# A change to a kernel

A Trainium2 kernel in raw Bass. Each change is traced through the code before it is run; then its result is given, and at the end why.

## The inputs

From the reference program:

~~~python
D_MODEL = 1024
BATCH = 1
SEQ = 512
DEPTH = 2
N_MIXERS = 2
N_POOL_GROUPS = 4
POOL_GROUP = D_MODEL // N_POOL_GROUPS
POOL_WINDOWS = (2, 4, 8, 16)
N_HEADS = 16
QK_NOPE = 64
QK_ROPE = 32
V_HEAD = 64
Q_LORA = D_MODEL // 4
KV_LORA = D_MODEL // 8
ROPE_THETA = 10000.0
D_FF = 11 * D_MODEL // 4
Q_BLOCK = 128
EPS = 1e-6
N_MOD = 9
N_POOL_LAYERS = (DEPTH + 1) // 2
N_MLA_LAYERS = DEPTH // 2
ATTN_SCALE = (QK_NOPE + QK_ROPE) ** -0.5
HEAD_DIM = 64
SB_HEADS = 8
SB_WIDTH = SB_HEADS * HEAD_DIM
NSA_HEADS = 8
NSA_KV_HEADS = 2
NSA_GROUP = NSA_HEADS // NSA_KV_HEADS
NSA_WIDTH = NSA_HEADS * HEAD_DIM
NSA_KV_WIDTH = NSA_KV_HEADS * HEAD_DIM
NSA_BRANCHES = 3
CMP_LEN = 32
CMP_STRIDE = 16
CMP_HIDDEN = 256
SEL_BLOCK = 64
SEL_TOP_N = 8
WINDOW = 512
NORM_EPS = 1e-6
FORCED_BONUS = 1e4
NEG_INF = -1e30
N_IN = 4 * SB_WIDTH + NSA_WIDTH + 6 * NSA_KV_WIDTH + NSA_BRANCHES * NSA_HEADS + NSA_WIDTH + 2 * D_MODEL
_drawn_inputs = setup_inputs
def setup_inputs(seed=0):
    out = dict(first_inputs(seed))
    for name, value in second_inputs(seed + 1).items():
        if name != "x":
            out[name + "_2"] = value
    return out
def setup_inputs(seed=0):
    import zlib
    import numpy as np
    out = dict(_drawn_inputs(seed))
    spreads = {}
    factors = {'pool_b': 3.956,
     'mla_q_norm': 6.183,
     'norm_g_2': 8.0,
     'q_norm_g_2': 8.0,
     'k_norm_g_2': 8.0,
     'cmp_pe_2': 8.0,
     'cmp_b1_2': 8.0}
    for name, (base, spread) in spreads.items():
        noise = np.random.default_rng([zlib.crc32(name.encode()), seed]).standard_normal(out[name].shape)
        drawn = base * np.exp(spread * noise) if base else spread * noise
        out[name] = __import__('jax').numpy.asarray(drawn.astype(out[name].dtype))
    for name, factor in factors.items():
        out[name] = (out[name] * factor).astype(out[name].dtype)
    return out
~~~

## The kernel

This version passes the check below. Parts that the changes do not touch are left out, as marked.

~~~python
from contextlib import ExitStack
import numpy as np
import concourse.bass as bass
from concourse import mybir
ALU = mybir.AluOpType
ACT = mybir.ActivationFunctionType
AXX = mybir.AxisListType.X
F32 = mybir.dt.float32
F32R = mybir.dt.float32r
I32 = mybir.dt.int32
P = 128
D = 1024
# ... lines 13 to 54 left out
class Chain:
    def __init__(self, engine, sem):
        self.engine, self.sem, self.n = engine, sem, 0
    def link(self, instruction):
        instruction.then_inc(self.sem, 1)
        self.n += 1
    def sync(self):
        self.engine.wait_ge(self.sem, self.n)
    def step(self, instruction):
        self.link(instruction)
# ... lines 65 to 81 left out
def kernel_program(nc, stream, ada, xT, params, consts, constsr, pool_band, mla_rope, rope_cst,
                   pos, w2, held, out, NU):
    col = param_columns()
    with ExitStack() as ctx:
# ... lines 86 to 93 left out
        keys_hi = nc.alloc_sbuf_tensor_at("keys_hi", [P, 2, 2, S], F32R, offset=x_base)
        keys_lo = nc.alloc_sbuf_tensor_at("keys_lo", [P, 2, 2, S], F32R, offset=x_base + 16 * S)
# ... lines 96 to 186 left out
        x_held, x_back = sem("x_held"), sem("x_back")
# ... lines 188 to 494 left out
        def column_dve(dve, own_order, to, gains, index, weight=1.0):
# ... lines 496 to 524 left out
        def post_chunk_dve(dve, own_order, L, n, g, y):
# ... lines 526 to 542 left out
            else:
                own_order.step(product)
                added = dve.tensor_tensor(rstd[:], rstd[:], tb[:, 1], ALU.add)
                if L != "pool" and n < NC - 1:
                    own_order.link(added)
                    dve.wait_ge(sq_ready.sem, sq_ready.at(F) + 2 * n + 2)
                    own_order.link(dve.tensor_tensor(std[:], std[:], sq[:, 0], ALU.add))
# ... lines 550 to 597 left out
        def post_dve(dve, own_order, L, y, after, columns, shift, ahead):
# ... lines 599 to 613 left out
            def move(c):
                own_order.link(dve.tensor_tensor(ta[:, c % 2], y(c), psum[:, 6], ALU.mult))
# ... lines 616 to 1151 left out
        def pool_dve(dve, own_order, L):
            b, scale = col.at["pool_b"], col.at["pool_scale"]
            post_columns(dve, own_order, L)
            own_order.link(dve.tensor_tensor(pool_col[:, 0], bcol[:], par[:, scale:scale + NC], ALU.mult))
# ... lines 1156 to 1159 left out
            own_order.link(dve.tensor_tensor(band_lo[:, 0], band[:, 0, :, edges[0]],
# ... lines 1161 to 1638 left out
        def mla_dve(dve, order, L):
# ... lines 1640 to 1670 left out
            def by_cosine(r):
                dve.wait_ge(evac.sem, evac.at(("g", g + r)))
                dve.wait_ge(h_ready.sem, h_ready.at((L, "rot", r - 2 if r >= 2 else "k")))
                order.link(dve.tensor_tensor(tb[:, r % 2], rotary(r), mrope[:, 0], ALU.mult))
# ... lines 1675 to 2004 left out
        def sb_keys(pair):
            if pair < 2:
                return ka[:, pair, 0], ka[:, pair, 1]
            return keys_hi[:, :, pair % 2], keys_lo[:, :, pair % 2]
# ... lines 2009 to 2060 left out
        def sb_act(act, order, L):
            def exps(m):
                if m < 16:
# ... lines 2064 to 2066 left out
                    for src, to in sb_spans(L, m):
                        order.link(act.activation(sb_t[:, to], src, ACT.Abs))
                    order.sync()
                    order.link(act.activation(sb_t[:, sb_all(m)], sb_t[:, sb_all(m)], ACT.Exp, scale=-1.0))
# ... lines 2071 to 2074 left out
            def weigh(m):
# ... lines 2076 to 2079 left out
                for n, (src, to) in enumerate(spans):
                    op = act.activation(sb_w[:, to], src, ACT.Exp)
                    if n + 1 < len(spans):
                        order.link(op)
# ... lines 2084 to 2101 left out
        def sb_dve(dve, order, L):
            def softpluses(m):
# ... lines 2104 to 2106 left out
                for src, to in sb_spans(L, m):
                    order.link(dve.scalar_tensor_tensor(out=sb_t[:, to], in0=src, scalar=0.0,
# ... lines 2109 to 2113 left out
            def split_weights(m):
# ... lines 2115 to 2122 left out
                for n, span in enumerate(spans):
                    op = dve.tensor_tensor(weights_low(h, span), sb_w[:, span], wt_hi[h % 2][:, span].bitcast(F32),
                                           ALU.subtract)
                    if n + 1 < len(spans):
                        order.link(op)
# ... lines 2128 to 2151 left out
        def nsa_attention(l):
# ... lines 2153 to 2155 left out
            def run(pe, t, i, dst):
# ... lines 2157 to 2162 left out
                moving = ((keys_hi[:, side, b, 0:w], keys_lo[:, side, b, 0:w]) if b < 2 else
# ... lines 2164 to 2286 left out
            return run
        def item(n):
            return nf[:, n], rotated_q[:, n] if n < 4 else rotated_k[:, n - 4]
        def item_scaled(n):
            return tb[:, n % 2] if n < 4 else rotated_k[:, n - 4]
        def item_gain(l, n):
            if n < 4:
                return qgain[:]
            c = col.at["k_norm_2"] + 3 * l + (1, 2, 0)[n - 4]
            return par[:, c:c + 1]
        def item_act(act, l, n):
            L, g = ("hy", l), own[("hy", l), "gb"] + B_Q + n
            act.wait_ge(prod.sem, prod.at(("g", g)))
            if n >= 2:
                act.wait_ge(sums.sem, sums.at((L, "rot", n - 2)))
            act.activation(sq[:, n % 2], bank(g), ACT.Square)
            sq_ready.give(act.activation(item(n)[0], bank(g), ACT.Copy, scale=item_gain(l, n)), (L, "n", n))
        def item_pe(pe, L, n):
            pe.wait_ge(sq_ready.sem, sq_ready.at((L, "n", n)))
            pe.matmul(psum[0:2 * ITEMS, 7], halves[:, 10 - 2 * n:22 - 2 * n], sq[:, n % 2], start=(n == 0),
                      stop=(n == ITEMS - 1), skip_group_check=True)
            if n >= 2:
                pe.wait_ge(turned_in.sem, turned_in.at((L, n - 2)))
            sums.give(pe.matmul(psum[:, 4 + n % 2], crf[:, 1], item(n)[0], start=True, stop=True), (L, "rot", n))
        def item_cosine_dve(dve, l, n):
            L, g = ("hy", l), own[("hy", l), "gb"] + B_Q + n
            dve.wait_ge(sq_ready.sem, sq_ready.at((L, "n", n)))
            evac.give(dve.scalar_tensor_tensor(out=item(n)[1], in0=bank(g), scalar=item_gain(l, n), in1=rcos[:, 0:S],
                                               op0=ALU.mult, op1=ALU.mult), ("g", g))
        def item_sine_dve(dve, order, L, n):
            dve.wait_ge(sums.sem, sums.at((L, "rot", n)))
            turned_in.give(dve.tensor_tensor(tb[:, n % 2], psum[:, 4 + n % 2], rsin[:, 0:S], ALU.mult), (L, n))
            dve.wait_ge(turned_in.sem, turned_in.at((L, n)))
            order.link(dve.tensor_tensor(item(n)[1], item(n)[1], tb[:, n % 2], ALU.add))
        def roots_act(act, L):
            act.wait_ge(sums.sem, sums.at((L, "rot", ITEMS - 1)))
            std_ready.give(act.activation(std[0:2 * ITEMS], psum[0:2 * ITEMS, 7], ACT.Sqrt, scale=1.0 / 64,
                                          bias=eps[0:2 * ITEMS, 0:1]), (L, "n"))
        def inverses_act(act, L):
            act.wait_ge(rstd_ready.sem, rstd_ready.at((L, "n")))
            part_hi.give(act.activation(inv_hi[0:2 * ITEMS], rstd[0:2 * ITEMS], ACT.Copy), (L, "inv"))
        def inverses_dve(dve, L):
            dve.wait_ge(std_ready.sem, std_ready.at((L, "n")))
            rstd_ready.give(dve.reciprocal(rstd[0:2 * ITEMS], std[0:2 * ITEMS]), (L, "n"))
            dve.wait_ge(part_hi.sem, part_hi.at((L, "inv")))
            h_ready.give(dve.tensor_tensor(inv_lo[0:2 * ITEMS], rstd[0:2 * ITEMS],
                                           inv_hi[0:2 * ITEMS].bitcast(F32), ALU.subtract), (L, "inv"))
        def item_spread_pe(pe, L, n):
            if n >= 2:
                pe.wait_ge(scaled.sem, scaled.at((L, "rot", n - 2)))
            rows = pick[0:2 * ITEMS, P * n:P * n + P]
            pe.matmul(psum[:, 6 + n % 2], rows, inv_hi[0:2 * ITEMS], start=True, stop=False)
            spread.give(pe.matmul(psum[:, 6 + n % 2], rows, inv_lo[0:2 * ITEMS], start=False, stop=True),
                        (L, "n", n))
        def item_scale_dve(dve, order, L, n):
            if n in (2, 3):
                dve.wait_ge(h_ready.sem, h_ready.at((L, "rot", n - 2)))
                order.sync()
            dve.wait_ge(spread.sem, spread.at((L, "n", n)))
            scaled.give(dve.tensor_tensor(item_scaled(n), item(n)[1], psum[:, 6 + n % 2], ALU.mult), (L, "rot", n))
        SIDES = ((slice(0, 64), 0), (slice(64, 128), 1))
        OTHER = (slice(64, 128), slice(0, 64))
        def item_hi_act(act, L, n):
            act.wait_ge(scaled.sem, scaled.at((L, "rot", n)))
            for rows, side in SIDES:
                dst = (nq_first, nq_second)[side][rows, n] if n < 4 else keys_hi[rows, side, n - 4]
                op = act.activation(dst, item_scaled(n)[rows], ACT.Copy)
            part_hi.give(op, (L, "rot", n))
        def item_lo_dve(dve, order, L, n):
            dve.wait_ge(part_hi.sem, part_hi.at((L, "rot", n)))
            for rows, side in SIDES:
                src = item_scaled(n)[rows]
                if n < 4:
                    tile = (nq_first, nq_second)[side]
                    op = dve.tensor_tensor(tile[OTHER[side], n], src, tile[rows, n].bitcast(F32), ALU.subtract)
                    if side == 0:
                        order.link(op)
                    continue
                high = keys_hi[rows, side, n - 4].bitcast(F32)
                order.link(dve.tensor_copy(keys_hi[OTHER[side], side, n - 4], high))
# ... lines 2367 to 2377 stand in the diff
            act.wait_ge(evac.sem, evac.at(("g", own[L, "gb"] + G_W[0])))
            sq_ready.give(act.activation(sq[:, 0, 0:32], kcf[:], ACT.Square), (L, "n", 6))
        def key_root_act(act, L):
            act.wait_ge(sums.sem, sums.at((L, "n", 6)))
            std_ready.give(act.activation(std[:, 0:32], psum[:, 7, 0:32], ACT.Sqrt, scale=1.0 / 64,
                                          bias=eps[:, 0:1]), (L, "n", 6))
        def key_norm_pe(pe, L):
            pe.wait_ge(sq_ready.sem, sq_ready.at((L, "n", 6)))
            sums.give(pe.matmul(psum[:, 7, 0:32], crf[:, 0], sq[:, 0, 0:32], start=True, stop=True), (L, "n", 6))
        def key_rotate_pe(pe, L):
            pe.wait_ge(scaled.sem, scaled.at((L, "xn", 6)))
            sums.give(pe.matmul(psum[:, 6, 0:32], crf[:, 1], tb[:, 1, KEY["x"]], start=True, stop=True), (L, "rot", 6))
        def key_norm_dve(dve, l):
            L = ("hy", l)
            dve.wait_ge(std_ready.sem, std_ready.at((L, "n", 6)))
            rstd_ready.give(dve.reciprocal(rstd[:, 0:32], std[:, 0:32]), (L, "n", 6))
            dve.wait_ge(rstd_ready.sem, rstd_ready.at((L, "n", 6)))
            scaled.give(dve.scalar_tensor_tensor(out=tb[:, 1, KEY["x"]], in0=kcf[:], scalar=item_gain(l, 6),
                                                 in1=rstd[:, 0:32], op0=ALU.mult, op1=ALU.mult), (L, "xn", 6))
        def key_rotate_dve(dve, order, L):
            dst, scratch = tb[:, 1, KEY["turned"]], tb[:, 1, KEY["scratch"]]
            dve.wait_ge(scaled.sem, scaled.at((L, "xn", 6)))
            order.step(dve.tensor_tensor(dst, tb[:, 1, KEY["x"]], rcos[:, S:S + 32], ALU.mult))
            dve.wait_ge(sums.sem, sums.at((L, "rot", 6)))
            order.step(dve.tensor_tensor(scratch, psum[:, 6, 0:32], rsin[:, S:S + 32], ALU.mult))
            scaled.give(dve.tensor_tensor(dst, dst, scratch, ALU.add), (L, "rot", 6))
        def key_hi_act(act, L):
            act.wait_ge(scaled.sem, scaled.at((L, "rot", 6)))
            for rows, side in SIDES:
                op = act.activation(kc_hi[rows, side], tb[rows, 1, KEY["turned"]], ACT.Copy)
            part_hi.give(op, (L, "rot", 6))
        def key_lo_dve(dve, order, L):
            dve.wait_ge(part_hi.sem, part_hi.at((L, "rot", 6)))
            for rows, side in SIDES:
                src, high = tb[rows, 1, KEY["turned"]], kc_hi[rows, side].bitcast(F32)
                order.link(dve.tensor_copy(kc_hi[OTHER[side], side], high))
                order.link(dve.tensor_tensor(kc_lo[rows, side], src, high, ALU.subtract))
                op = dve.tensor_tensor(kc_lo[OTHER[side], side], src, high, ALU.subtract)
            h_ready.give(op, (L, "rot", 6))
        def hybrid_pe(pe, l):
            L = ("hy", l)
            attention = nsa_attention(l)
            u, g = own[L, "ua"], own[L, "ga"]
            if l == 1:
                full_pe(pe, L)
                spread_pe(pe, (L, "pre"), 5, 5)
            dense_first(pe, L, u, g, 4)
            for c in range(4, 8):
                dense(pe, u + c, g + c)
            natural_pe(pe, u + 8, g + 8, 2, S, 4)
            for c in range(4):
                dense(pe, u + 12 + c, g + 12 + c)
            if l == 0:
                pe.wait_ge(part_hi.sem, part_hi.at("crr"))
                pe.wait_ge(stage_loaded, own[L, "loaded0"])
            pe.wait_ge(evac.sem, evac.at(("g", g + 15)))
            sb_pe(pe, L)
            u, g = own[L, "ub"], own[L, "gb"]
            for p in range(8):
                dense(pe, u + p, g + p)
                if p > B_Q:
                    item_pe(pe, L, p - B_Q - 1)
            natural_pe(pe, u + B_N, g + G_N, 3, NAT2, 3,
                       between=lambda m: item_pe(pe, L, ITEMS - 1) if m == 1 else None)
            def hidden(kv, m):
                to = g + G_H[kv]
                if m == 0:
                    pe.wait_ge(h_ready.sem, h_ready.at((L, "f", kv)))
                    free_bank(pe, to)
                v = u + B_H[kv][m]
                pe.wait_ge(lo_ready, v + 1)
                ws = [tuple(w[:, v % RING, 256 * a:256 * a + 256] for w in (w_hi, w_lo)) for a in range(4)]
                fs = [tuple(f[:, 62 * (4 * m + a):62 * (4 * m + a) + 62] for f in ((f_hi, f_lo), (f1_hi, f1_lo))[kv])
                      for a in range(4)]
                mm = three_passes(pe, bank(to)[0:62, 0:256], fs, ws, first=(m == 0), last=(m == 3), skip=True)
                prod.give(mm, ("u", v))
            def transposed(kv):
                to = g + G_T[kv]
                free_bank(pe, to)
                pe.wait_ge(evac.sem, evac.at(("g", g + G_H[kv])))
# ... lines 2458 to 2529 left out
        def hybrid_act(act, order, l, before):
# ... lines 2531 to 2539 left out
            act.dma_start(held, X[:]).then_inc(x_held, 16)
# ... lines 2541 to 2547 left out
            for c in range(8):
# ... lines 2549 to 2552 left out
                if c == 6:
                    act.wait_ge(x_held, 16 * (l + 1))
                act.wait_ge(prod.sem, prod.at(("g", g + c)))
                for rows, side in SIDES:
# ... lines 2557 to 2629 left out
            item_hi_act(act, L, 3)
            high(16)
            item_hi_act(act, L, 4)
            high(17)
            item_hi_act(act, L, 5)
            high(18)
            gate_hidden(1)
            high(19)
            high(20)
            hidden_silu(0)
            high(21)
            high(22)
            gate_hidden(2)
            high(23)
            key_square_act(act, l)
            high(24)
            key_root_act(act, L)
            hidden_silu(1)
            gate_hidden(3)
            key_hi_act(act, L)
            act.wait_ge(prod.sem, prod.at(("g", g + G_W[1])))
            act.wait_ge(scaled.sem, scaled.at((L, "vc")))
            evac_hi.give(act.activation(vc_hi[0:NCMP, 0:3:2, :],
                                        bank(g + G_W[1])[0:NCMP, 0:P].rearrange("p (a n) -> p a n", a=2),
                                        ACT.Copy), g + G_W[1])
            softmax_act(act, L, attention, nsa_extra(L))
            act.dma_start(X[:], held).then_inc(x_back, 16)
            u = own[L, "uc"]
            for n in range(NC):
                if n % 2 == 0:
                    split_hi(act, u + n // 2 + LEAD)
                split_value_act(act, (L, "mg", n), sq[:, n % 2], mg_hi[:, n], 0.5)
            u = own[L, "ud"]
            preload(act, ACT.Sqrt)
            for n in range(NC):
                split_hi(act, u + n + LEAD)
        def tables_dve(dve, order, L):
            a, t = flat(ta, TAB), flat(pn, TAB)
            dve.wait_ge(stage_loaded, own[L, "loaded1"])
            order.step(dve.tensor_copy(a[:, 0:S], posi[:]))
            order.step(dve.tensor_reduce(t[:, 0:32], a[:, 0:S].rearrange("p (a b) -> p a b", b=16), AXX, ALU.add))
            order.link(dve.tensor_scalar(a[:, S + 31:S + 32], t[:, 31:32], 1.0 / 32, None, ALU.mult))
            order.step(dve.tensor_tensor(a[:, S:S + 31], t[:, 0:31], t[:, 1:32], ALU.add))
            order.step(dve.tensor_scalar(a[:, S:S + 31], a[:, S:S + 31], 1.0 / 32, None, ALU.mult))
            order.step(dve.tensor_scalar(a, a, rc[:, 0:1], None, ALU.mult))
            magic = 1.5 * 2 ** 23
            two_pi = 6.283185307179586
            c1 = 6.28125
            c2 = 2029.0 / 2 ** 20
            c3 = two_pi - c1 - c2
            for k in range(2):
                r = flat((tb, sq)[k], TAB)
                order.step(dve.tensor_scalar(t, a, 1 / two_pi, 0.25 * k, ALU.mult, ALU.add))
                order.step(dve.tensor_scalar(t, t, magic, None, ALU.add))
                order.step(dve.tensor_scalar(t, t, magic, None, ALU.subtract))
                order.step(dve.scalar_tensor_tensor(out=r, in0=t, scalar=-c1, in1=a, op0=ALU.mult, op1=ALU.add))
                order.step(dve.scalar_tensor_tensor(out=r, in0=t, scalar=-c2, in1=r, op0=ALU.mult, op1=ALU.add))
                order.step(dve.scalar_tensor_tensor(out=r, in0=t, scalar=-c3, in1=r, op0=ALU.mult, op1=ALU.add))
                if k:
                    order.step(dve.tensor_scalar(r, r, two_pi / 4, None, ALU.add))
                scaled.give(dve.tensor_scalar(r, r, 3.1415925, -3.1415925, ALU.min, ALU.max), (L, "angle", k))
            dve.wait_ge(value.sem, value.at((L, "trig", 1)))
            order.step(dve.tensor_scalar(rsin[:], rsin[:], rc[:, 1:2], None, ALU.mult))
        def hybrid_dve(dve, order, l):
            L = ("hy", l)
            attention = nsa_attention(l)
            ng = col.at["norm_g_2"] + 8 * l
            if l == 1:
                full_dve(dve, L)
                pre_dve(dve, L, par[:, ng:ng + 8])
            u, g = own[L, "ua"], own[L, "ga"]
            order.link(dve.memset(va_hi[:, :, :, 1, :].bitcast(F32), 0.0))
            order.step(dve.memset(va_lo[:, :, :, 1, :].bitcast(F32), 0.0))
            for c in range(8):
                split_lo(dve, u + c + LEAD)
                if c < 4:
                    rows, side = SIDES[c % 2]
                    if l == 0 and c == 2:
                        dve.wait_ge(part_hi.sem, part_hi.at("crr"))
                    order.link(dve.memset(ka[rows, :, 1 - c // 2, 1 - side].bitcast(F32), 0.0))
                    evac_split_dve(dve, g + c, ya_hi[:, c], ya_lo[:, c], 0.125)
                    continue
                if c == 6:
                    dve.wait_ge(x_held, 16 * (l + 1))
                dve.wait_ge(evac_hi.sem, evac_hi.at(g + c))
                hi, lo = sb_keys(c - 4)
                for rows, side in SIDES:
                    op = dve.tensor_tensor(lo[rows, side], bank(g + c)[rows], hi[rows, side].bitcast(F32), ALU.subtract)
# ... lines 2718 to 2724 stand in the diff
                    va_lo[:, t, :, 0:3:2, :], bank(g + 8 + t).rearrange("p (a b n) -> p a b n", a=4, b=2),
                    va_hi[:, t, :, 0:3:2, :].bitcast(F32), ALU.subtract), ("g", g + 8 + t))
            for c in range(4):
                split_lo(dve, u + 12 + c + LEAD)
                dve.wait_ge(prod.sem, prod.at(("g", g + 12 + c)))
                evac.give(dve.tensor_copy(za[:, c], bank(g + 12 + c)), ("g", g + 12 + c))
            sb_dve(dve, order, L)
            u, g = own[L, "ub"], own[L, "gb"]
            order.link(dve.memset(nv_hi[:, :, :, 1, :].bitcast(F32), 0.0))
            order.link(dve.memset(nv_lo[:, :, :, 1, :].bitcast(F32), 0.0))
            order.link(dve.memset(kcf[:], 0.0))
            order.link(dve.memset(vc_lo[:].bitcast(F32), 0.0))
            order.link(dve.memset(kc_hi[:].bitcast(F32), 0.0))
            order.link(dve.memset(kc_lo[:].bitcast(F32), 0.0))
            scaled.give(dve.memset(vc_hi[:].bitcast(F32), 0.0), (L, "vc"))
            order.step(dve.memset(halves[:], 0.0))
            order.link(dve.memset(halves[0:64, 10:11], 1.0))
            order.link(dve.memset(halves[64:128, 11:12], 1.0))
            c = col.at["q_norm_2"] + l
            order.link(dve.tensor_scalar(qgain[:], par[:, c:c + 1], 0.125, None, ALU.mult))
            order.sync()
            tables_dve(dve, order, L)
            for kv in range(2):
                dve.wait_ge(prod.sem, prod.at(("g", g + kv)))
                for side in range(2):
                    for odd in range(2):
                        op = dve.tensor_copy(zk[64 * odd:64 * odd + 64, kv, side],
                                             bank(g + kv)[64 * side:64 * side + 64, odd:S:2])
                        if side + odd < 2:
                            order.link(op)
                evac.give(op, ("g", g + kv))
            for kv in range(2):
                pe_col = col.at["cmp_pe"] + 32 * l + 16 * kv
                dve.wait_ge(evac.sem, evac.at(("g", g + kv)))
                for side in range(2):
                    for a in range(2):
                        blocks_of = zk[:, kv, side].rearrange("p (j b) -> p b j", b=8)[:, :, a:a + 31]
                        dst = f_sum[kv][:].rearrange("p (q s j) -> p q s j", q=16, s=2)[:, 8 * a:8 * a + 8, side]
                        op = dve.tensor_tensor(dst, blocks_of,
                                               par[:, pe_col + 8 * a:pe_col + 8 * a + 8].unsqueeze(2).broadcast_to((P, 8, 31)),
                                               ALU.add)
                        if side == 1 and a == 1:
                            scaled.give(op, (L, "f", kv))
                        else:
                            order.link(op)
            for kv in range(2):
                split_value_dve(dve, (L, "f", kv), f_sum[kv][:], (f_hi, f1_hi)[kv][:], (f_lo, f1_lo)[kv][:])
            for n in range(ITEMS):
                item_cosine_dve(dve, l, n)
                if n:
                    item_sine_dve(dve, order, L, n - 1)
            item_sine_dve(dve, order, L, ITEMS - 1)
            order.sync()
            inverses_dve(dve, L)
            for t in range(4):
                dve.wait_ge(evac_hi.sem, evac_hi.at(g + G_N + t))
                order.link(dve.tensor_tensor(
                    nv_lo[:, t, :, 0:3:2, :],
                    bank(g + G_N + t)[:, 0:256].rearrange("p (a b n) -> p a b n", a=2, b=2),
                    nv_hi[:, t, :, 0:3:2, :].bitcast(F32), ALU.subtract))
                evac.give(dve.tensor_copy(gt[:, t], bank(g + G_N + t)[:, 256:NAT2]), ("g", g + G_N + t))
            def gate_hidden(n):
                dve.wait_ge(prod.sem, prod.at(("g", g + G_Z[n])))
                evac.give(dve.tensor_copy(zb[:, n], bank(g + G_Z[n])), ("g", g + G_Z[n]))
            def scale_pair(first):
                for n in (first, first + 1):
                    item_scale_dve(dve, order, L, n)
                for n in (first, first + 1):
                    item_lo_dve(dve, order, L, n)
            def hidden_out(kv):
                dve.wait_ge(prod.sem, prod.at(("g", g + G_H[kv])))
                evac.give(dve.tensor_copy(tb[0:62, 0, 0:256], bank(g + G_H[kv])[0:62, 0:256]), ("g", g + G_H[kv]))
            def hidden_turned(kv):
                dve.wait_ge(prod.sem, prod.at(("g", g + G_T[kv])))
                evac.give(dve.tensor_copy(flat(hid, 124), bank(g + G_T[kv])[:, 0:124]), ("g", g + G_T[kv]))
            scale_pair(0)
            dve.wait_ge(value.sem, value.at((L, "gates")))
            for t in range(4):
                op = dve.tensor_scalar(gt[:, t, 0:8], gt[:, t, 0:8], rc[:, 2 + t:3 + t], None, ALU.mult)
                if t < 3:
                    order.link(op)
# ... lines 2806 to 3042 left out
def kernel(x, c, ada_w, ada_b, norm_g, ffn_w_in, ffn_w_out, pool_w, pool_b, pool_scale, mla_w_in,
# ... lines 3044 to 3101 left out
    held = nc.dram_tensor("x_held", (P, NC, S), F32, kind="Internal").ap()
# ... lines 3103 to 3105 left out
~~~

## The check

Each version is built for the chip and then run in the instruction-level simulator with its race detector on. The run must end, and the outputs must be finite and agree with the reference within bounds. A version can fail by a data race, a semaphore race, a deadlock, NaN or inf, wrong values, a read of memory that it has not written, or a refusal by the build. The simulator fills memory that was never written with NaN and refuses most reads of bytes that still belong to an earlier tile.

## Change 1, to the kernel above

~~~diff
--- before.py
+++ after.py
@@ -2367,11 +2367,6 @@
                 order.link(dve.tensor_tensor(keys_lo[rows, side, n - 4], src, high, ALU.subtract))
                 op = dve.tensor_tensor(keys_lo[OTHER[side], side, n - 4], src, high, ALU.subtract)
             h_ready.give(op, (L, "rot", n))
-        def key_zeros_dve(dve, order, l):
-            dve.wait_ge(x_held, 16 * (l + 1))
-            for rows, side in SIDES:
-                for tile in (keys_hi, keys_lo):
-                    order.link(dve.memset(tile[rows, 1 - side].bitcast(F32), 0.0))
         KEY = {"x": slice(0, 32), "turned": slice(32, 64), "scratch": slice(64, 96)}
         def key_square_act(act, l):
             L = ("hy", l)
@@ -2718,7 +2713,7 @@
                 evac.give(op, ("g", g + c))
             for m in range(4):
                 split_lo(dve, u + 8 + m + LEAD)
-            key_zeros_dve(dve, order, l)
+            dve.wait_ge(x_held, 16 * (l + 1))
             for t in range(4):
                 dve.wait_ge(evac_hi.sem, evac_hi.at(g + 8 + t))
                 evac.give(dve.tensor_tensor(
~~~

### Trace

1. The diff, hunk by hunk.
   - Hunk 1 deletes `key_zeros_dve`: a wait on `x_held` at 16(l+1), then four memsets, each linked to `order`, over `keys_hi` and `keys_lo` at `tile[rows, 1 - side]`.
   - Hunk 2 replaces the call in `hybrid_dve`, after `split_lo(dve, u + 8 + m + LEAD)`, with the bare wait `dve.wait_ge(x_held, 16 * (l + 1))`. No shape, bank, tag or allocation changes.

2. What the deleted memsets covered. `keys_hi` is `[P, 2, 2, S]`, indexed by row, side, block and column. With `SIDES = ((slice(0, 64), 0), (slice(64, 128), 1))`, the trips were:
   - side 0: `keys_hi[0:64, 1]`, then `keys_lo[0:64, 1]`;
   - side 1: `keys_hi[64:128, 0]`, then `keys_lo[64:128, 0]`.

   Each covers both blocks, 2·512 = 1024 elements per partition. Together they are the off-diagonal halves.

3. Does the wait or the count go wrong? `x_held` gets 16 per layer from `act.dma_start(held, X[:]).then_inc(x_held, 16)`: 16 at l=0 and 32 at l=1. DVE already waits for the same value at `if c == 6:`, so the new wait is met at once and has no deadlock in it. `Chain.link` raises `n` together with its increment, and `sync` waits for the current `n`. Four fewer links lower both by four, so no later `order.sync()` waits for a missing increment.

4. Who else writes those halves before the stick-breaking stage `sb_pe`? For c = 4..7 the key chunks go to `hi, lo = sb_keys(c - 4)`.
   - c = 4, 5: pairs 0 and 1, in `ka`.
   - c = 6: pair 2, `keys_hi[:, :, 0], keys_lo[:, :, 0]`.
   - c = 7: pair 3, block 1 of the same tensors.

   The DVE loop writes `lo[rows, side]`: `keys_lo[0:64, 0]`, then `keys_lo[64:128, 1]`. These are the diagonal halves only. The ACT loop has the same `for rows, side in SIDES` head; its body is left out, but DVE subtracts `hi[rows, side]` after `evac_hi`, so ACT's output includes that same diagonal half. No printed line writes `[rows, 1 - side]` before `sb_pe`.

5. Could the later item code be the writer? `item_lo_dve` does write `keys_hi[OTHER[side], side, n - 4]` and the matching `keys_lo`. For n = 4, 5 these are blocks 0 and 1, so every half is filled for the sliding and selected branches. But `item_scale_dve` and `item_lo_dve` come after `sb_dve(dve, order, L)` in `hybrid_dve`. The NSA reader is therefore safe without the zeros; the earlier stage gets nothing from it.

6. What do the halves hold instead? `keys_hi` sits at `x_base` and `keys_lo` at `x_base + 16 * S`. One such tensor is 2·2·512·4 = 8192 bytes = 16·S per partition. The two cover 32·S bytes, the size of an `NC`×`S` fp32 X (8 chunks). The DMA to `held` saves X before the overlay and `act.dma_start(X[:], held)` restores it afterwards. The halves thus still hold the residual stream's values: written and finite. A NaN from unwritten memory does not follow, and the remaining `x_held` wait still orders overlay writes after the save.

7. Does the stick-breaking stage read them? The body of `sb_pe` is left out. The printed evidence is the layout: `sb_keys` returns views of the same form for all pairs, `ka[:, pair, 0]` or `keys_hi[:, :, pair % 2]`, with all 128 partitions and a side axis. For pairs 0 and 1 the off-diagonal halves are still cleared by `order.link(dve.memset(ka[rows, :, 1 - c // 2, 1 - side].bitcast(F32), 0.0))`:
   - c = 0 and 1 clear the low part for the two row halves;
   - c = 2 and 3 clear the high part.

   Queries are evacuated whole as `ya_hi[:, c]`, two heads over 128 partitions. A side axis with a zeroed other half serves a 128-row contraction, where zeros cancel the other head's query. The Trainium skill's TensorE page gives a matmul as `lhsT.T @ rhs`, so nonzero rows 64..127 of side 0 add the second head's query times X to the first head's score. A row-sliced read would escape this, but would leave the side axis and the `ka` zeros without use.

8. Size and order. Pairs 2 and 3 are heads 4..7, half of `SB_HEADS`, in both layers. Their scores gain a dot product over 64 stray rows of the residual. The result passes through `ACT.Exp` into the weights, so the error is not of rounding size. The reads come after the X save and the key evacuations, hence no new race shows. The removed instructions leave no operand illegal.

9. Weighing. Waits and counts close. The one fault is the lost clearing of the off-diagonal halves before the stick-breaking scores, met on every schedule if that stage contracts over 128 rows, as the layout indicates. A refusal over stale bytes is less likely, since the bytes are written and reached through a deliberate overlay. The forecast is finite but wrong values.

Verdict before the run: it gives wrong values (chance of passing: 4 in 100).

### Result

The version read memory that it had not written, or went out of bounds.

~~~text
RuntimeError: Attempt to read data for sbuf tensor keys_hi_50 (id: 7) accessed memory that's potentially conflicting with
  - X_49 (line 89, 
~~~

## Why change 1 failed

Another version passed the same check. Against the failing version:

~~~diff
--- before.py
+++ after.py
@@ -2367,6 +2367,11 @@
                 order.link(dve.tensor_tensor(keys_lo[rows, side, n - 4], src, high, ALU.subtract))
                 op = dve.tensor_tensor(keys_lo[OTHER[side], side, n - 4], src, high, ALU.subtract)
             h_ready.give(op, (L, "rot", n))
+        def key_zeros_dve(dve, order, l):
+            dve.wait_ge(x_held, 16 * (l + 1))
+            for rows, side in SIDES:
+                for tile in (keys_hi, keys_lo):
+                    order.link(dve.memset(tile[rows, 1 - side].bitcast(F32), 0.0))
         KEY = {"x": slice(0, 32), "turned": slice(32, 64), "scratch": slice(64, 96)}
         def key_square_act(act, l):
             L = ("hy", l)
@@ -2705,7 +2710,7 @@
                     evac_split_dve(dve, g + c, ya_hi[:, c], ya_lo[:, c], 0.125)
                     continue
                 if c == 6:
-                    dve.wait_ge(x_held, 16 * (l + 1))
+                    key_zeros_dve(dve, order, l)
                 dve.wait_ge(evac_hi.sem, evac_hi.at(g + c))
                 hi, lo = sb_keys(c - 4)
                 for rows, side in SIDES:
~~~

The deciding rule comes from the check's own text and the message: most reads of bytes that still belong to an earlier tile are refused. `keys_hi` and `keys_lo` are allocated at `x_base`, over the bytes of `X`.

After the save to `held`, the printed DVE loop evacuates chunks 6 and 7 into `[rows, side]` only; ACT's loop has the same head, and its body is left out. In the printed lines the other halves, `tile[rows, 1 - side]`, were claimed for the new names before the stage only by the four memsets of `key_zeros_dve`. With those gone, they remain X's bytes until `item_lo_dve`, which runs after `sb_dve`. A read of `keys_hi` that includes them meets "potentially conflicting with X_49". The reader is likely a score matmul of `sb_pe`; the message is cut before it names one, and that body is left out.

The repair restores the function and calls it at `if c == 6:`, once `x_held` is met, so the halves are written under the new names before the stage. It touches other halves than the chunk writes, so the earlier position does not disturb them. This cures the fault: zeros are the values needed.

A chip has no tile ownership. There the likely full 128-row contraction would add residual values to the scores of pairs 2 and 3, finite and wrong (not run).

The trace in hindsight. Steps 2, 4 and 5 reached the cause: the off-diagonal halves have no writer before `sb_pe`. The error is in step 9. Step 6's "written and finite" is true of the values, but step 9 takes it to settle ownership and ranks a refusal lower "since the bytes are written and reached through a deliberate overlay". It was assumed that bytes written under `X` count as written for `keys_hi`.

The check states the opposite: the simulator "refuses most reads of bytes that still belong to an earlier tile". Step 6 had itself computed that the two tensors cover X exactly, 32·S bytes. Joined to step 4, this gives a refusal at the first read, before any output can be compared. For the same reason, step 8's "leave no operand illegal" does not hold in this simulator. The wrong values of step 8 are what would likely follow without that checker.

The other counts hold: four memsets, 8192 bytes per tensor, 16 and 32 on `x_held`, and the `ka` clears.

To carry over. When a change drops the initial writes of a tensor laid over another's bytes, ask who writes each part under the new name before its first read. Values left by the earlier tensor lead this simulator, for most reads, to refuse the read before wrong numbers can show.
